# A change to a kernel

A Trainium2 kernel in raw Bass. Each change is traced through the code before it is run; then its result is given, and at the end why.

## The inputs

From the reference program:

~~~python
D_MODEL = 1024
BATCH = 1
SEQ = 128
DEPTH = 2
DEC_BATCH = 1
DEC_SEQ = 128
PAST_LEN = 128
F32 = jnp.float32
GRID_W = 64
HEAD_DIM = 64
HEADS_PER_GROUP = D_MODEL // (4 * HEAD_DIM)
MIX_WIDTH = 4 * HEADS_PER_GROUP * HEAD_DIM
WIN_HEADS = HEADS_PER_GROUP
WIN_KV_HEADS = WIN_HEADS // 2
WINDOW = 128
BLOCK = 128
DIFF_HEADS = HEADS_PER_GROUP
DIFF_HALF = HEAD_DIM // 2
MLA_HEADS = HEADS_PER_GROUP
MLA_Q_RANK = 3 * D_MODEL // 16
MLA_KV_RANK = D_MODEL // 8
MLA_NOPE = HEAD_DIM
MLA_ROPE = HEAD_DIM // 2
MLA_VDIM = HEAD_DIM
NA_HEADS = HEADS_PER_GROUP
NA_ROWS = 8
NA_COLS = 16
D_FF = ((8 * D_MODEL // 3 + 127) // 128) * 128
N_EXPERTS = 8
TOP_K = 2
D_FF_EXPERT = 7 * D_MODEL // 2
ROPE_THETA = 10000.0
EPS = 1e-6
NEG_INF = -1e30
DENSE_KEY_LIMIT = 2048
Q_BLOCK = 128
IN_WIDTH = sum(IN_SIZES)
kernel_name = 'hybrid_diffusion_parallel_heads_step'
~~~

The reference program's inputs, by name, type and shape:

~~~text
x_prompt: float32 [1, 128, 1024]
x_sample: float32 [1, 128, 1024]
cache_win_k: float32 [1, 2, 2, 128, 64]
cache_win_v: float32 [1, 2, 2, 128, 64]
cache_diff_k: float32 [1, 2, 4, 128, 64]
cache_diff_v: float32 [1, 2, 4, 128, 64]
cache_mla_ckv: float32 [1, 2, 128, 128]
cache_mla_kpe: float32 [1, 2, 128, 32]
cache_na_k: float32 [1, 2, 4, 128, 64]
cache_na_v: float32 [1, 2, 4, 128, 64]
c: float32 [1, 1024]
c_ctx: float32 [1024]
w_ada: float32 [2, 1024, 6144]
b_ada: float32 [2, 6144]
norm_mix_pre: float32 [2, 1024]
norm_mix_post: float32 [2, 1024]
norm_ffn_pre: float32 [2, 1024]
norm_ffn_post: float32 [2, 1024]
w_in: float32 [2, 1024, 2400]
w_o: float32 [2, 1024, 1024]
win_sink: float32 [2, 4]
diff_lq1: float32 [2, 32]
diff_lk1: float32 [2, 32]
diff_lq2: float32 [2, 32]
diff_lk2: float32 [2, 32]
diff_subln: float32 [2, 64]
mla_q_norm: float32 [2, 192]
mla_kv_norm: float32 [2, 128]
mla_wuq: float32 [2, 192, 384]
mla_wukv: float32 [2, 128, 512]
na_rpb: float32 [2, 4, 15, 31]
ffn_w_gate: float32 [1, 1024, 2816]
ffn_w_up: float32 [1, 1024, 2816]
ffn_w_down: float32 [1, 2816, 1024]
moe_router: float32 [1, 1024, 8]
moe_w_gate: float32 [1, 8, 1024, 3584]
moe_w_up: float32 [1, 8, 1024, 3584]
moe_w_down: float32 [1, 8, 3584, 1024]
~~~

## The kernel

This version passes the check below. Parts that the changes do not touch are left out, as marked.

~~~python
import math
from contextlib import ExitStack
import numpy as np
import concourse.bass as bass
from concourse import mybir
F32 = mybir.dt.float32
F32R = mybir.dt.float32r
I32 = mybir.dt.int32
ALU = mybir.AluOpType
ACT = mybir.ActivationFunctionType
AX = mybir.AxisListType.X
P = 128
D = 1024
KT = D // P
DEPTH = 2
EPS = 1e-6
GRID_W = 64
HD = 64
NA_COLS = 16
RPB_R, RPB_C = 15, 31
IN_W = 2400
FF = 2816
# ... lines 23 to 29 stand in the diff
WIN_N = 480
NWIN = IN_W // WIN_N
NFF = FF // 256
NJ = FE // 512
# ... lines 34 to 36 left out
C_COS64, C_SIN64, C_COS32, C_SIN32, C_REV8, C_NEGH, C_SEL = 768, 832, 896, 928, 960, 968, 970
C_N = C_SEL + 2
# ... lines 39 to 48 left out
def constants():
# ... lines 50 to 60 left out
    for width, cc, sc in ((64, C_COS64, C_SIN64), (32, C_COS32, C_SIN32)):
# ... lines 62 to 67 left out
            c[:, sc + o:sc + o + h] = np.concatenate([-np.sin(ang), np.sin(ang)], 1)
    c[:, C_REV8:C_REV8 + 8] = 8 - np.arange(8)
    for s in range(2):
# ... lines 71 to 85 stand in the diff
    return FFN_U + 3 * NFF if which else wo_u(l, 1) + 2
def bcast_row(src, l, n, parts=P):
    return bass.AP(tensor=src.tensor, offset=l * n, ap=[[0, parts], [1, n]])
def program(nc, ins, outs):
    (x_prompt, x_sample, cwk, cwv, cdk, cdv, cckv, ckpe, cnk, cnv, c_lat, c_ctx, w_ada, b_ada,
     n_mix_pre, n_mix_post, n_ffn_pre, n_ffn_post, w_in, w_o, win_sink, lq1, lk1, lq2, lk2, subln,
     q_norm, kv_norm, wuq_d, wukv_d, rpb, fwg, fwu, fwd, router, mwg, mwu, mwd, consts) = ins
    (y_prompt, y_sample, nwk, nwv, ndk, ndv, nckv, nkpe, nnk, nnv) = outs
    with ExitStack() as ctx:
        def sb(name, shape, dt=F32):
            return ctx.enter_context(nc.sbuf_tensor(name, shape, dt))
        def sem(name):
            return ctx.enter_context(nc.semaphore(name))
        raw = sb("raw", [P, NRAW, UNIT])
        w_hi = sb("w_hi", [P, NSPL, UNIT], F32R)
        w_lo = sb("w_lo", [P, NSPL, UNIT], F32R)
        cst = sb("cst", [P, C_N])
        x = sb("x", [P, 2, D])
# ... lines 104 to 111 stand in the diff
        gcol = sb("gcol", [P, 4, DEPTH, KT])
        stat = sb("stat", [P, 144])
        par = sb("par", [P, R_N])
        small = sb("small", [P, 256])
        otmp = sb("otmp", [P, 256])
# ... lines 117 to 156 left out
        rows_g = region[0:64, 9256:9384]
        rows_b = region[0:96, 9384:9512]
# ... lines 159 to 162 left out
        ps = ctx.enter_context(nc.psum_tensor("ps", [P, 8, 512], F32))
        def ident(n=P):
            return cst[0:n, C_ID:C_ID + n]
        def h_of(l, which):
            return hT if which else hTn
        raw_in = [sem(f"raw_in{i}") for i in range(NRAW)]
        hi_done, lo_done, hi_used, used = sem("hi_done"), sem("lo_done"), sem("unit_hi_used"), sem("unit_used")
        in_cst, in_c, in_g = sem("in_cst"), sem("in_c"), sem("in_g")
        in_x = [sem("in_x0"), sem("in_x1")]
        in_rtr = sem("in_rtr")
# ... lines 173 to 179 stand in the diff
        csq, crs = sem("c_sq"), sem("c_rstd")
        cnorm = sem("c_norm")
        m_done = sem("moe_done")
        qr_ready = sem("qr_ready")
        prep_mm = [sem("prep_mm0"), sem("prep_mm1")]
        prep_evac = [sem("prep_evac0"), sem("prep_evac1")]
        scores, sm_bias, probs_ready, pT, pt_evac, o_mm, o_evac = (sem(n) for n in ("scores", "softmax_bias", "probs_ready", "probs_T", "probs_T_evac", "o_mm", "o_evac"))
        sink_d, sink_e = sem("sink_arg"), sem("sink_exp")
        lam_s, lam_e = sem("lam_sums"), sem("lam_exp")
        dsq, drs, o_ready, oT, o_hi, o_lo = (sem(n) for n in ("diff_sq", "diff_rstd", "o_ready", "o_T", "o_hi", "o_lo"))
        psq, prs, gb, gbs, x_upd = (sem(n) for n in ("post_sq", "post_rstd", "gate_bcast", "gate_bcast_sbuf", "x_updated"))
        f_sil, f_h, f_T, f_hi, f_lo = (sem(n) for n in ("ffn_silu", "ffn_h", "ffn_hT", "ffn_h_hi", "ffn_h_lo"))
        r_mm, r_rowT, r_row, r_diff, r_exp, r_pos, r_ready = (sem(n) for n in ("rt_logits", "rt_rows", "rt_rows_evac", "rt_diff", "rt_exp", "rt_pos", "rt_ready"))
        m_pick, m_gath, m_xhi, m_xlo, m_pw, m_bT, m_back = (sem(n) for n in ("moe_pick", "moe_gather", "moe_x_hi", "moe_x_lo", "moe_pick_w", "moe_back_T", "moe_back"))
        m_sil, m_h, m_T, m_hi, m_lo = (sem(n) for n in ("moe_silu", "moe_h", "moe_hT", "moe_h_hi", "moe_h_lo"))
        m_y0, m_y1, m_c, m_acc = (sem(n) for n in ("moe_y_half0", "moe_y_half1", "moe_comb", "moe_acc"))
        out_ctx = [sem("out_ctx0"), sem("out_ctx1")]
        out_x = sem("out_x")
# ... lines 198 to 205 stand in the diff
            return P * (1 + s)
        def prep_copies(s, step, b):
            nk, k = nk_of(s), keys[s]
            def halves(i, src):
# ... lines 210 to 234 left out
        def proj_copies(s, j):
            src = ps[:, 2 + 2 * (j % 2) + s, :]
# ... lines 237 to 239 left out
            return [(proj[s][:, 0:256].rearrange("p (r g d) -> p r g d", r=2, g=2),
                     src[:, 0:256].rearrange("p (g r d) -> p r g d", r=2, g=2)),
                    (proj[s][:, 256:WIN_N], src[:, 256:WIN_N])]
        def score_view(s):
            if s == 0:
# ... lines 245 to 251 stand in the diff
            return w_lo[:, c % NSPL, n]
# ... lines 253 to 319 stand in the diff
            with sp.If(n > CAP):
                moe_pass(1)
            for s, y in ((0, y_prompt), (1, y_sample)):
                sp.wait_ge(x_upd, 7 + s)
                sp.dma_start(y[0], x[:, s, :]).then_inc(out_x, 16)
            sp.wait_ge(out_x, 32)
            for l in range(DEPTH):
                sp.wait_ge(out_ctx[l], NOUT)
        @block.gpsimd
        def _(pool):
            steps = [0]
            def link(i):
                steps[0] += 1
                i.then_inc(pool_step, 1)
                pool.wait_ge(pool_step, steps[0])
            pool.dma_start(rows_c[0:8, :], c_ctx.rearrange("(k n) -> k n", k=KT)).then_inc(in_c, 16)
            pool.dma_start(rows_c[8:16, :], c_lat[0].rearrange("(k n) -> k n", k=KT)).then_inc(in_c, 16)
            pool.dma_start(cst[:, :], consts).then_inc(in_cst, 16)
            pool.dma_start(x[:, 0, :], x_prompt[0]).then_inc(in_x[0], 16)
            pool.dma_start(x[:, 1, :], x_sample[0]).then_inc(in_x[1], 16)
            for i, v in enumerate((n_mix_pre, n_mix_post, n_ffn_pre, n_ffn_post)):
                pool.dma_start(rows_g[16 * i:16 * i + 16, :], v.rearrange("l (k n) -> (l k) n", k=KT)).then_inc(in_g, 16)
            pool.dma_start(rows_b, b_ada.rearrange("l (k n) -> (l k) n", n=P)).then_inc(in_g, 16)
# ... lines 343 to 360 left out
            def layer_loads(l):
# ... lines 362 to 374 left out
                for i in range(2):
                    src = wuq_d[l, 96 * i:96 * i + 96, :].rearrange("p (h d) -> p h d", h=4)
# ... lines 377 to 379 left out
                src = wukv_d[l].rearrange("p (h d) -> p h d", h=4)
# ... lines 381 to 385 left out
                for qr in range(2):
                    for kr in range(2):
                        first = (l * 4 * RPB_R + kr - qr + 7) * RPB_C - (GRID_W - 1) + NA_COLS - 1
# ... lines 389 to 391 left out
            def context_outputs(l):
                pool.wait_ge(win_evac[0], NWIN * (l + 1))
# ... lines 394 to 399 left out
            for l in range(DEPTH):
# ... lines 401 to 406 left out
                for s in range(2):
# ... lines 408 to 412 left out
                    pool.tensor_tensor(stat[:, o + 4:o + 6], stat[:, o + 2:o + 4],
                                       cst[:, C_NEGH:C_NEGH + 1].to_broadcast([P, 2]), ALU.pow).then_inc(crs, 1)
# ... lines 415 to 427 left out
            post(1, 1)
        @block.scalar
# ... lines 430 to 441 stand in the diff
                split[0] = max(split[0], end)
            steps = [0]
            def link(i):
                steps[0] += 1
                i.then_inc(act_step, 1)
# ... lines 447 to 458 stand in the diff
                    if q < 2:
                        act.wait_ge(in_x[s], 16)
# ... lines 461 to 463 left out
                for s in range(2):
                    q = 4 * l + 2 * which + s
                    act.wait_ge(nrs, q + 1)
                    act.activation(xn[:, s, :], x[:, s, :], ACT.Copy, scale=stat[:, 3 * q + 2:3 * q + 3]).then_inc(nxn, 1)
            def norm_hi(l, which):
                for s in range(2):
                    act.wait_ge(nh, 4 * l + 2 * which + s + 1)
                    act.activation(x_hi[:, s, :], h_of(l, which)[s], ACT.Copy).then_inc(nhi, 1)
# ... lines 472 to 478 left out
            def exps(l, i):
# ... lines 480 to 483 left out
                for h in range(4):
                    src = probs[:, s, h, 0:nk] if biased else score_view(s)[:, h, :]
# ... lines 486 to 491 left out
            def post_sq(l, which):
                for s in range(2):
                    q = 4 * l + 2 * which + s
                    if q < 6:
                        act.wait_ge(used, y_end(l, which))
                        src, dst = ps[:, 2 + 2 * s:4 + 2 * s, :], junk.rearrange("p (a b) -> p a b", a=2)
                    else:
                        src, dst = acc[s], junk
# ... lines 500 to 506 left out
            def ffn():
# ... lines 508 to 535 left out
            def moe(p):
# ... lines 537 to 543 left out
                def y_half(e):
                    act.wait_ge(used, 42 * e + (b + 42))
                    act.activation(y_sb[:, 0:512], ps[:, 2, :], ACT.Copy).then_inc(m_y0, 1)
                def expert(e, first):
                    n0 = 7 * e + 56 * p
                    hi(7 * e, b)
                    hi(7 * e, b + 1)
                    if not first:
                        y_half(e - 1)
                    for k in range(2, 6):
                        hi(7 * e, b + k)
                    silu(42 * e + (b + 4))
                    hi(7 * e, b + 6)
                    act.wait_ge(m_bT, e + (8 * p + 1))
                    if not first:
                        act.wait_ge(m_c, 2 * e + 16 * p)
                    elif p:
                        act.wait_ge(m_c, 16 * p)
                    act.activation(back, ps[:, 1, 0:256].rearrange("p (s c) -> p s c", s=2), ACT.Copy).then_inc(m_back, 1)
                    h_round(n0)
                    for k in range(3, 6):
                        hi(7 * e, b + 4 + k)
                    silu(42 * e + (b + 8))
                    with act.Fori(2, NJ) as j:
                        for k in range(3):
                            hi(7 * e + (j - 1), b + 4 + k)
                        h_round(n0 + j - 1)
                        for k in range(3, 6):
                            hi(7 * e + (j - 1), b + 4 + k)
                        silu(42 * e + 6 * j + (b + 2))
                    hi(7 * e, b + 40)
                    hi(7 * e, b + 41)
                    h_round(n0 + (NJ - 1))
                    gathered_hi(e + (9 * p + 1))
                gathered_hi(9 * p)
                expert(0, True)
                with act.Fori(1, NE) as e:
# ... lines 581 to 592 stand in the diff
                    act.wait_ge(out_ctx[l - 1], NOUT)
                for j in range(NWIN):
                    split_to(win_u(l, j) + 3)
                    act.wait_ge(used, win_end(l, j))
                    for dst, src in proj_copies(0, j):
                        last = act.activation(dst, src, ACT.Copy)
                    last.then_inc(win_evac[0], 1)
                act.wait_ge(win_evac[0], NWIN * (l + 1))
                for s in range(2):
                    if s:
                        act.wait_ge(win_evac[1], NWIN * (l + 1))
# ... lines 604 to 607 left out
                    if s == 0:
                        act.activation(kp4[0].rearrange("p (h d) -> p h d", h=4),
                                       proj[0][:, KPE:KPE + 32].unsqueeze(1).to_broadcast([P, 4, 32]), ACT.Copy).then_inc(kp4_ready[0], 1)
                act.wait_ge(lam_s, l + 1)
# ... lines 612 to 651 stand in the diff
            n = act.value_load(flag[0:1, 0:1], min_val=0, max_val=2 * P)
            with act.If(n > CAP):
# ... lines 654 to 659 left out
        def _(dve):
            steps, split = [0], [0]
            def link(i):
                steps[0] += 1
                i.then_inc(dve_step, 1)
                dve.wait_ge(dve_step, steps[0])
            def lo(t, c):
                dve.wait_ge(hi_done, 6 * t + (c + 1))
# ... lines 668 to 695 stand in the diff
                    link(dve.tensor_tensor(mtmp[:, :, :], src, b2(bcol[:, l, k, :], 2), ALU.add))
# ... lines 697 to 703 stand in the diff
                    dve.tensor_tensor(gdiag(4 * l + 2 * which + s).rearrange("p (k n) -> p k n", k=KT),
                                      cst[:, C_ID:C_ID + P].unsqueeze(1).to_broadcast([P, KT, P]), b2(g, P),
                                      ALU.mult).then_inc(diag_ready, 1)
# ... lines 707 to 719 stand in the diff
                    dve.wait_ge(nhi, 4 * l + 2 * which + s + 1)
                    dve.tensor_sub(x_lo[:, s, :], h_of(l, which)[s], x_hi[:, s, :]).then_inc(nlo, 1)
# ... lines 722 to 735 left out
            def prep(l, k):
# ... lines 737 to 740 left out
                if step == "BM":
                    mask = cst[:, C_MASK:C_MASK + P].unsqueeze(1).to_broadcast([P, 4, P])
                    dve.tensor_tensor(bm.rearrange("p (h k) -> p h k", h=4), ps[:, b, :].rearrange("p (h k) -> p h k", h=4),
                                      mask, ALU.add).then_inc(prep_evac[1], 1)
# ... lines 745 to 763 left out
            def soft_pre(l, i):
# ... lines 765 to 768 left out
                mx, nb = sm[:, s, 0:4], sm[:, s, 4:8]
# ... lines 770 to 827 left out
            def ffn():
# ... lines 829 to 901 left out
            def moe(p):
# ... lines 903 to 917 left out
                def expert(e, first):
                    n0 = 7 * e + 56 * p
                    lo(7 * e, b)
                    lo(7 * e, b + 1)
                    if not first:
                        y_half(e - 1)
                    for k in range(2, 5):
                        lo(7 * e, b + k)
                    if not first:
                        accumulate(e - 1)
                    lo(7 * e, b + 5)
                    hidden(n0)
                    lo(7 * e, b + 6)
                    lo(7 * e, b + 7)
                    h_rest(n0)
                    dve.wait_ge(m_bT, e + (8 * p + 1))
                    dve.wait_ge(m_gath, e + (9 * p + 1))
                    picks(p, e + 1)
                    lo(7 * e + 1, b + 2)
                    lo(7 * e + 1, b + 3)
                    hidden(n0 + 1)
                    with dve.Fori(2, NJ) as j:
                        for k in range(3):
                            lo(7 * e + (j - 1), b + 4 + k)
                        h_rest(n0 + j - 1)
                        for k in range(3, 6):
                            lo(7 * e + (j - 1), b + 4 + k)
                        hidden(n0 + j)
                    lo(7 * e, b + 40)
                    lo(7 * e, b + 41)
                    h_rest(n0 + (NJ - 1))
                    gathered_lo(e + (9 * p + 1))
                picks(p, 0)
                gathered_lo(9 * p)
                expert(0, True)
                with dve.Fori(1, NE) as e:
                    expert(e, False)
                y_half(NE - 1)
                accumulate(NE - 1)
# ... lines 957 to 969 stand in the diff
                    for dst, src in proj_copies(1, j):
                        last = dve.tensor_copy(dst, src)
                    last.then_inc(win_evac[1], 1)
                dve.wait_ge(win_evac[1], NWIN * (l + 1))
# ... lines 974 to 992 left out
                for i in range(2):
                    o = R_LAM + 64 * i
                    last = dve.tensor_tensor_reduce(out=xn[:, 1, 512 + 32 * i:544 + 32 * i], in0=par[:, o:o + 32], in1=par[:, o + 32:o + 64],
                                                    scale=1.0, scalar=0.0, op0=ALU.mult, op1=ALU.add, accum_out=lam[:, i:i + 1])
                last.then_inc(lam_s, 1)
                dve.wait_ge(lam_e, l + 1)
                link(dve.scalar_tensor_tensor(out=lam[:, 4:5], in0=lam[:, 3:4], scalar=-lam_init, in1=lam[:, 2:3],
                                              op0=ALU.add, op1=ALU.subtract))
# ... lines 1001 to 1020 stand in the diff
                    o4 = xn[:, s, 256:512].rearrange("p (h d) -> p h d", h=4)
                    st = 80 + 12 * n
                    link(dve.tensor_tensor(o4, o4, b2(stat[:, st:st + 4], HD), ALU.mult))
                    dve.tensor_tensor(o4, o4, par[:, R_SUB:R_SUB + 64].unsqueeze(1).to_broadcast([P, 4, HD]),
                                      ALU.mult).then_inc(o_ready, 1)
                for s in range(2):
                    dve.wait_ge(o_hi, 2 * l + s + 1)
# ... lines 1028 to 1037 stand in the diff
                    ffn()
                    residual(0, 1)
            route()
# ... lines 1041 to 1049 left out
        def _(pe):
            def products(t, c, tiles):
                pe.wait_ge(hi_done, 6 * t + (c + 1))
# ... lines 1053 to 1055 left out
                last.then_inc(hi_used, 1)
                pe.wait_ge(lo_done, 6 * t + (c + 1))
                for out, xh, xl, w, start, stop in tiles:
                    last = pe.matmul(out, xh, split_lo(c, w), start=False, stop=stop, skip_group_check=True)
                last.then_inc(used, 1)
            def xcols(s, k):
                return x_hi[:, s, P * k:P * k + P], x_lo[:, s, P * k:P * k + P]
            pe.wait_ge(in_cst, 16)
# ... lines 1064 to 1088 stand in the diff
                for s in range(2):
                    q = 4 * l + 2 * which + s
                    if q >= 2:
                        pe.wait_ge(gbs, q - q % 2)
                    pe.wait_ge(nxn, q + 1)
                    for k in range(KT):
                        last = pe.transpose(ps[:, 2 * s + k // 4, cols(k % 4, P)], xn[:, s, cols(k, P)], ident())
                    last.then_inc(nT, 1)
            def gates(l, which, s):
                q = 4 * l + 2 * which + s
                pe.wait_ge(diag_ready, q + 1)
# ... lines 1100 to 1104 left out
            def prep(l, k):
                for s in range(2):
# ... lines 1107 to 1112 left out
                    elif k == 0:
                        pe.wait_ge(win_evac[s], NWIN * (l + 1))
# ... lines 1115 to 1218 left out
            def attention(l):
                for k in range(np_(1)):
# ... lines 1221 to 1237 stand in the diff
                    if s == 0:
                        pe.wait_ge(pt_evac, 10 * (l + 1))
                    else:
                        pe.wait_ge(o_evac, 10 * (l + 1))
# ... lines 1242 to 1247 stand in the diff
                for j in range(2):
                    for h in range(2):
                        tiles = [(ps[:, 2 + 2 * s + j, :], *xcols(s, 4 * h + k), cols(k, 512), h == 0 and k == 0, h == 1 and k == 3)
# ... lines 1251 to 1308 left out
            def moe(p):
# ... lines 1310 to 1342 left out
                def expert(e, first):
                    n0 = 7 * e + 56 * p
                    pe.wait_ge(m_xhi, e + (9 * p + 1))
                    pe.wait_ge(m_xlo, e + (9 * p + 1))
                    pe.wait_ge(m_sil, n0 + 1)
                    gate_up(7 * e, b, 0)
                    pe.wait_ge(m_h, n0 + 1)
                    gate_up(7 * e, b + 2, 1)
                    if not first:
                        combine(e - 1)
                    for t in range(2):
                        last = pe.transpose(ps[:, 1, cols(t, P)], pickw[:, t, :], ident())
                    last.then_inc(m_bT, 1)
                    pe.wait_ge(m_sil, n0 + 2)
                    gate_up(7 * e, b + 4, 0)
                    hidden_T(n0)
                    gate_up(7 * e + 1, b, 1)
                    if not first:
                        pe.wait_ge(m_acc, 2 * e + 16 * p)
                    elif p:
                        pe.wait_ge(m_acc, 16 * p)
                    down(7 * e + 1, b + 2, n0, first=True)
                    with pe.Fori(2, NJ) as j:
                        pe.wait_ge(m_sil, n0 + j + 1)
                        gate_up(7 * e + (j - 1), b + 4, 0)
                        hidden_T(n0 + j - 1)
                        gate_up(7 * e + j, b, 1)
                        down(7 * e + j, b + 2, n0 + j - 1)
                    hidden_T(n0 + (NJ - 1))
                    gather(e + 1)
                    down(7 * e, b + 40, n0 + (NJ - 1), final=True)
# ... lines 1374 to 1378 left out
                expert(0, True)
                with pe.Fori(1, NE) as e:
# ... lines 1381 to 1403 stand in the diff
                for j in range(NWIN):
                    if j >= 2:
                        for s in range(2):
                            pe.wait_ge(win_evac[s], NWIN * l + j - 1)
# ... lines 1408 to 1413 left out
                ada(l, 20)
                ada(l, 21)
# ... lines 1416 to 1422 stand in the diff
                    pe.wait_ge(f_lo, NFF)
                    pe.wait_ge(f_h, NFF)
# ... lines 1425 to 1453 left out
~~~

## The check

Each version is built for the chip and then run in the instruction-level simulator with its race detector on. The run must end, and the outputs must be finite and agree with the reference within bounds. A version can fail by a data race, a semaphore race, a deadlock, NaN or inf, wrong values, a read of memory that it has not written, or a refusal by the build. The simulator fills memory that was never written with NaN and refuses most reads of bytes that still belong to an earlier tile.

## Change 1, to the kernel above

~~~diff
--- before.py
+++ after.py
@@ -23,7 +23,6 @@
 NE = 8
 FE = 3584
 QR = 192
-CM = 72
 UNIT = 2048
 NRAW = 6
 NSPL = 2
@@ -71,15 +70,40 @@
         c[s, C_SEL + s] = c[s + 2, C_SEL + s] = 1.0
     c[:, C_NEGH] = -0.5
     return c
-BASE = [0, 38 + 3 * NFF]
-FFN_U = BASE[0] + 38
-MOE_U = BASE[1] + 38
-def ada_u(l, c):
-    return BASE[l] + 2 * c + (0 if c < 4 else 2 * NWIN if c < 10 else 2 * NWIN + 4)
+def stream():
+    units = []
+    for l in range(DEPTH):
+        if l == 0:
+            units += [("ada", 0, n) for n in (4, 5, 6, 7, 0, 1, 2, 3)]
+            units += [("win", 0, n) for n in range(2 * NWIN)]
+        else:
+            units += [("win", 1, 0), ("win", 1, 1)]
+            units += [("ada", 1, n) for n in (4, 5, 6, 7, 0, 1, 2, 3)]
+            units += [("win", 1, n) for n in range(2, 2 * NWIN)]
+        units += [("ada", l, n) for n in range(8, 15)]
+        units += [("wo", l, 0), ("wo", l, 1)]
+        units += [("ada", l, n) for n in range(15, 20)]
+        units += [("wo", l, 2), ("wo", l, 3)]
+        units += [("ada", l, n) for n in range(20, 24)]
+        if l == 0:
+            units += [("ffn", 0, n) for n in range(3 * NFF)]
+    return units
+STREAM = stream()
+ADA = [u for u in STREAM if u[0] == "ada"]
+SPLIT = [u for u in STREAM if u[0] != "ada"]
+AT = {u: r for r, u in enumerate(STREAM)}
+FFN_R, FFN_U = AT["ffn", 0, 0], SPLIT.index(("ffn", 0, 0))
+MOE_R, MOE_U = len(STREAM), len(SPLIT)
+def raw_of(c):
+    return AT[SPLIT[c]] if c < MOE_U else c - MOE_U + MOE_R
+def ada_end(l, n):
+    return ADA.index(("ada", l, n)) + 1
+def section_end(l, k):
+    return max(ada_end(l, 4 * k + i) for i in range(4))
 def win_u(l, j):
-    return BASE[l] + 8 + 2 * j
+    return SPLIT.index(("win", l, 0)) + 2 * j
 def wo_u(l, j):
-    return BASE[l] + 20 + 2 * NWIN + 2 * j
+    return SPLIT.index(("wo", l, 0)) + 2 * j
 def win_end(l, j):
     return win_u(l, j) + 2
 def y_end(l, which):
@@ -104,8 +128,7 @@
         xn = sb("xn", [P, 2, D])
         x_hi = sb("x_hi", [P, 2, D], F32R)
         x_lo = sb("x_lo", [P, 2, D], F32R)
-        cond = sb("cond", [P, KT, CM], F32R)
-        mrow = sb("mrow", [4, D])
+        cond = sb("cond", [P, KT, 2])
         mod = sb("mod", [P, DEPTH, 6, KT, 2])
         mtmp = sb("mtmp", [P, KT, 2])
         bcol = sb("bcol", [P, DEPTH, 6, KT])
@@ -173,7 +196,7 @@
         in_layer = [sem("in_layer0"), sem("in_layer1")]
         cond_T, cond_ready = sem("cond_T"), sem("cond_ready")
         qz_zero, cond_silu, init_T, init_cols = sem("qz_zero"), sem("cond_silu"), sem("init_T"), sem("init_cols")
-        row_evac, col_mm, mod_ready, diag_ready = sem("row_evac"), sem("col_mm"), sem("mod_ready"), sem("gate_diag_ready")
+        ada_used, mod_ready, diag_ready = sem("ada_unit_used"), sem("mod_ready"), sem("gate_diag_ready")
         nsq, nrs, nxn, nT, nh, nhi, nlo = (sem(n) for n in ("norm_sq", "norm_rstd", "norm_rows", "norm_T", "norm_h", "norm_hi", "norm_lo"))
         win_evac = [sem("win_evac0"), sem("win_evac1")]
         roped, kp4_ready = sem("roped"), [sem("kp4_ready0"), sem("kp4_ready1")]
@@ -198,8 +221,9 @@
         pool_step, act_step, dve_step = sem("pool_step"), sem("act_step"), sem("dve_step")
         NOUT = 8 * 16
         N_LAYER = (6 + 2 + 6 + 8 + 4) * 16
-        def ada_ps(k):
-            return ps[:, 6, 64 + 16 * k:80 + 16 * k]
+        def ada_ps(l, k):
+            o = 64 + 16 * (6 * l + k)
+            return ps[:, 6, o:o + 16]
         def np_(s):
             return len(PREP[s])
         def nk_of(s):
@@ -245,7 +269,7 @@
                 return ps[:, 2, :].rearrange("p (h k) -> p h k", h=4)
             return ps[:, 4:6, :].rearrange("p a (b k) -> p (a b) k", b=2)
         def width(u):
-            return 4 * WIN_N if any(win_u(l, 0) <= u < win_u(l, NWIN) for l in range(DEPTH)) else UNIT
+            return 4 * WIN_N if u < MOE_U and SPLIT[u][0] == "win" else UNIT
         def split_hi(c, n):
             return w_hi[:, c % NSPL, n]
         def split_lo(c, n):
@@ -253,67 +277,112 @@
         block = ctx.enter_context(nc.Block())
         @block.sync
         def _(sp):
-            def load(u, slot, dst, src):
-                if not (isinstance(u, int) and u < NRAW):
-                    sp.wait_ge(lo_done, u - NRAW + 1)
+            def slot_free(r):
+                if r < NRAW:
+                    return
+                before = STREAM[r - NRAW] if r - NRAW < MOE_R else None
+                if before is None:
+                    sp.wait_ge(lo_done, r - NRAW - MOE_R + MOE_U + 1)
+                elif before[0] == "ada":
+                    sp.wait_ge(ada_used, ada_end(*before[1:]))
+                else:
+                    sp.wait_ge(lo_done, SPLIT.index(before) + 1)
+            def fetch(slot, dst, src):
                 sp.dma_start(dst, src).then_inc(raw_in[slot], 16)
-            def load_k(u, src, rows0, cols, col0=0):
-                dst = raw[:, u % NRAW, 0:4 * cols].rearrange("p (k n) -> p k n", k=4)
-                load(u, u % NRAW, dst, src[rows0:rows0 + 512, col0:col0 + cols].rearrange("(k p) n -> p k n", p=P))
-            def ada(l, c):
-                for h in range(2):
-                    load_k(ada_u(l, c) + h, w_ada[l], 512 * h, 512, 512 * c)
-            for l in range(DEPTH):
-                for c in range(4):
-                    ada(l, c)
-                for j in range(NWIN):
-                    for h in range(2):
-                        load_k(win_u(l, j) + h, w_in[l], 512 * h, WIN_N, WIN_N * j)
-                for c in range(4, 10):
-                    ada(l, c)
-                for j in range(2):
-                    for h in range(2):
-                        load_k(wo_u(l, j) + h, w_o[l], 512 * h, 512, 512 * j)
-                for c in range(10, 12):
-                    ada(l, c)
-                if l == 0:
-                    def ffn_gu(u, slot, w, f):
-                        load(u, slot, raw[:, slot, :].rearrange("p (k n) -> p k n", k=KT),
-                             w[0, :, bass.ds(256 * f, 256)].rearrange("(k p) n -> p k n", p=P))
-                    def ffn_d(u, slot, f):
-                        load(u, slot, raw[:, slot, :].rearrange("p (t n) -> p t n", t=2),
-                             fwd[0, bass.ds(256 * f, 256), :].rearrange("(t p) n -> p t n", p=P))
-                    ffn_gu(FFN_U, FFN_U % NRAW, fwg, 0)
-                    ffn_gu(FFN_U + 1, (FFN_U + 1) % NRAW, fwu, 0)
-                    with sp.Fori(0, (NFF - 1) // 2) as i:
-                        for k in range(2):
-                            u, s0 = 6 * i + (FFN_U + 2 + 3 * k), FFN_U + 2 + 3 * k
-                            ffn_gu(u, s0 % NRAW, fwg, 2 * i + (k + 1))
-                            ffn_gu(u + 1, (s0 + 1) % NRAW, fwu, 2 * i + (k + 1))
-                            ffn_d(u + 2, (s0 + 2) % NRAW, 2 * i + k)
-                    ffn_d(FFN_U + 3 * NFF - 1, (FFN_U + 3 * NFF - 1) % NRAW, NFF - 1)
-            def moe_gu(u, slot, w, e, j, h):
-                load(u, slot, raw[:, slot, :].rearrange("p (k n) -> p k n", k=4),
-                     w[0, bass.ds(e, 1), 512 * h:512 * h + 512, bass.ds(512 * j, 512)]
-                     .rearrange("a (k p) n -> p (a k) n", p=P))
-            def moe_d(u, slot, e, j, h):
-                load(u, slot, raw[:, slot, :].rearrange("p (t n) -> p t n", t=2),
-                     mwd[0, bass.ds(e, 1), bass.ds(512 * j + 256 * h, 256), :]
-                     .rearrange("a (t p) n -> p (a t) n", p=P))
+            def rows4(r, src, rows0, cols, col0):
+                slot_free(r)
+                fetch(r % NRAW, raw[:, r % NRAW, 0:4 * cols].rearrange("p (k n) -> p k n", k=4),
+                      src[rows0:rows0 + 512, col0:col0 + cols].rearrange("(k p) n -> p k n", p=P))
+            def ffn_gu(slot, w, f):
+                fetch(slot, raw[:, slot, :].rearrange("p (k n) -> p k n", k=KT),
+                      w[0, :, bass.ds(256 * f, 256)].rearrange("(k p) n -> p k n", p=P))
+            def ffn_d(slot, f):
+                fetch(slot, raw[:, slot, :].rearrange("p (t n) -> p t n", t=2),
+                      fwd[0, bass.ds(256 * f, 256), :].rearrange("(t p) n -> p t n", p=P))
+            def ffn_unit(n):
+                slot_free(FFN_R + n)
+                slot, f, k = (FFN_R + n) % NRAW, (n + 1) // 3, (n + 1) % 3
+                if n < 2:
+                    ffn_gu(slot, (fwg, fwu)[n], 0)
+                elif n == 3 * NFF - 1:
+                    ffn_d(slot, NFF - 1)
+                elif k < 2:
+                    ffn_gu(slot, (fwg, fwu)[k], f)
+                else:
+                    ffn_d(slot, f - 1)
+            for r, (what, l, n) in enumerate(STREAM[:FFN_R]):
+                if what == "ada":
+                    rows4(r, w_ada[l], 512 * (n % 2), 512, 512 * (n // 2))
+                elif what == "win":
+                    rows4(r, w_in[l], 512 * (n % 2), WIN_N, WIN_N * (n // 2))
+                else:
+                    rows4(r, w_o[l], 512 * (n % 2), 512, 512 * (n // 2))
+            for n in range(8):
+                ffn_unit(n)
+            with sp.Fori(1, (NFF - 1) // 2) as i:
+                for k in range(2):
+                    for q in range(3):
+                        n = 2 + 3 * k + q
+                        sp.wait_ge(lo_done, 6 * i + (FFN_U + n - NRAW + 1))
+                        slot = (FFN_R + n) % NRAW
+                        if q < 2:
+                            ffn_gu(slot, (fwg, fwu)[q], 2 * i + (k + 1))
+                        else:
+                            ffn_d(slot, 2 * i + k)
+            ffn_unit(3 * NFF - 1)
+            for r, (what, l, n) in list(enumerate(STREAM))[FFN_R + 3 * NFF:]:
+                if what == "ada":
+                    rows4(r, w_ada[l], 512 * (n % 2), 512, 512 * (n // 2))
+                elif what == "win":
+                    rows4(r, w_in[l], 512 * (n % 2), WIN_N, WIN_N * (n // 2))
+                else:
+                    rows4(r, w_o[l], 512 * (n % 2), 512, 512 * (n // 2))
+            def moe_gu(slot, w, e, j, h):
+                fetch(slot, raw[:, slot, :].rearrange("p (k n) -> p k n", k=4),
+                      w[0, bass.ds(e, 1), 512 * h:512 * h + 512, bass.ds(512 * j, 512)]
+                      .rearrange("a (k p) n -> p (a k) n", p=P))
+            def moe_d(slot, e, j, h):
+                fetch(slot, raw[:, slot, :].rearrange("p (t n) -> p t n", t=2),
+                      mwd[0, bass.ds(e, 1), bass.ds(512 * j + 256 * h, 256), :]
+                      .rearrange("a (t p) n -> p (a t) n", p=P))
             def moe_pass(p):
                 b = MOE_U + p * 42 * NE
-                with sp.Fori(0, NE) as e:
+                def free(t, c):
+                    sp.wait_ge(lo_done, 6 * t + (c - NRAW + 1))
+                def expert(e, first):
                     for k, w in ((0, mwg), (2, mwu)):
                         for h in range(2):
-                            moe_gu(42 * e + (b + k + h), (b + k + h) % NRAW, w, e, 0, h)
-                    with sp.Fori(1, NJ) as j:
+                            if first:
+                                slot_free(raw_of(b + k + h))
+                            else:
+                                free(7 * e, b + k + h)
+                            moe_gu(raw_of(b + k + h) % NRAW, w, e, 0, h)
+                    def block(j, first):
                         for k, w in ((0, mwg), (2, mwu)):
                             for h in range(2):
-                                moe_gu(42 * e + 6 * j + (b - 2 + k + h), (b + 4 + k + h) % NRAW, w, e, j, h)
+                                c = b + 4 + k + h
+                                if first:
+                                    slot_free(raw_of(c))
+                                else:
+                                    free(7 * e + (j - 1), c)
+                                moe_gu(raw_of(c) % NRAW, w, e, j, h)
                         for h in range(2):
-                            moe_d(42 * e + 6 * j + (b + 2 + h), (b + 8 + h) % NRAW, e, j - 1, h)
+                            c = b + 8 + h
+                            if first:
+                                slot_free(raw_of(c))
+                            else:
+                                free(7 * e + (j - 1), c)
+                            moe_d(raw_of(c) % NRAW, e, j - 1, h)
+                    if first:
+                        block(1, True)
+                    with sp.Fori(2 if first else 1, NJ) as j:
+                        block(j, False)
                     for h in range(2):
-                        moe_d(42 * e + (b + 40 + h), (b + 40 + h) % NRAW, e, NJ - 1, h)
+                        free(7 * e, b + 40 + h)
+                        moe_d(raw_of(b + 40 + h) % NRAW, e, NJ - 1, h)
+                expert(0, True)
+                with sp.Fori(1, NE) as e:
+                    expert(e, False)
             moe_pass(0)
             sp.wait_ge(r_ready, 1)
             n = sp.value_load(flag[0:1, 0:1], min_val=0, max_val=2 * P)
@@ -430,12 +499,13 @@
         def _(act):
             split = [0]
             def hi(t, c):
-                act.wait_ge(raw_in[c % NRAW], 16 * t + 16 * (c // NRAW + 1))
+                r = raw_of(c)
+                act.wait_ge(raw_in[r % NRAW], 16 * t + 16 * (r // NRAW + 1))
                 n = c - NSPL + 1
                 if n > 0:
                     act.wait_ge(hi_used, 6 * t + n)
                     act.wait_ge(lo_done, 6 * t + n)
-                act.activation(split_hi(c, slice(0, width(c))), raw[:, c % NRAW, 0:width(c)], ACT.Copy).then_inc(hi_done, 1)
+                act.activation(split_hi(c, slice(0, width(c))), raw[:, r % NRAW, 0:width(c)], ACT.Copy).then_inc(hi_done, 1)
             def split_to(end):
                 for u in range(split[0], end):
                     hi(0, u)
@@ -447,12 +517,6 @@
                 act.wait_ge(act_step, steps[0])
             act.wait_ge(in_c, 32)
             act.activation(rows_s, rows_c, ACT.Silu).then_inc(cond_silu, 1)
-            def rows(l, c):
-                n = 6 * l + c // 2
-                if c % 2 == 0 and n:
-                    act.wait_ge(col_mm, n)
-                act.wait_ge(used, ada_u(l, c) + 2)
-                act.activation(mrow[:, 512 * (c % 2):512 * (c % 2) + 512], ps[0:4, 7, :], ACT.Copy).then_inc(row_evac, 1)
             def norm_rows(l, which):
                 for s in range(2):
                     q = 4 * l + 2 * which + s
@@ -581,12 +645,7 @@
                     expert(e, False)
                 y_half(NE - 1)
             for l in range(DEPTH):
-                if l == 0:
-                    split_to(2)
                 norm_rows(l, 0)
-                for c in range(4):
-                    split_to(ada_u(l, c) + 3)
-                    rows(l, c)
                 split_to(win_u(l, 0) + 2)
                 norm_hi(l, 0)
                 if l:
@@ -612,40 +671,26 @@
                 act.activation(lam[:, 2:4], lam[:, 0:2], ACT.Exp).then_inc(lam_e, 1)
                 for k in range(np_(0)):
                     prep(l, k)
-                    if k in (3, 5, 7):
-                        split_to(ada_u(l, 4) + (k + 1) // 2)
-                    if k == 6:
-                        rows(l, 4)
-                split_to(ada_u(l, 6) + 1)
-                rows(l, 5)
                 for i in range(10):
                     exps(l, i)
-                    if i in (2, 4, 6, 8):
-                        rows(l, 5 + i // 2)
-                    if i < 7:
-                        split_to(ada_u(l, 6) + i + 2)
-                split_to(wo_u(l, 1))
+                    if i in (6, 8):
+                        split_to(wo_u(l, 0) + i // 2 - 2)
                 for s in range(2):
                     act.wait_ge(oT, 2 * l + s + 1)
                     act.activation(x_hi[:, s, :].rearrange("p (a b) -> p a b", a=2), ps[:, 4 * s:4 * s + 2, :],
                                    ACT.Copy).then_inc(o_hi, 1)
                 split_to(wo_u(l, 1) + 1)
                 gate_rows(l, 0, 0)
-                split_to(ada_u(l, 11))
+                split_to(wo_u(l, 2))
                 post_sq(l, 0)
                 gate_rows(l, 0, 1)
-                rows(l, 10)
                 norm_rows(l, 1)
-                split_to(ada_u(l, 12))
                 if l == 0:
                     norm_hi(l, 1)
-                rows(l, 11)
-                if l == 0:
                     ffn()
                     post_sq(0, 1)
                     gate_rows(0, 1, 0)
                     gate_rows(0, 1, 1)
-                    split_to(ada_u(1, 1))
             route()
             moe(0)
             act.wait_ge(r_ready, 1)
@@ -668,28 +713,25 @@
                 if c >= NSPL:
                     dve.wait_ge(used, 6 * t + (c - NSPL + 1))
                 n = slice(0, width(c))
-                dve.tensor_sub(split_lo(c, n), raw[:, c % NRAW, n], split_hi(c, n)).then_inc(lo_done, 1)
+                dve.tensor_sub(split_lo(c, n), raw[:, raw_of(c) % NRAW, n], split_hi(c, n)).then_inc(lo_done, 1)
             def split_to(end):
                 for u in range(split[0], end):
                     lo(0, u)
                 split[0] = max(split[0], end)
             def b2(v, n):
                 return v.unsqueeze(2).to_broadcast([P, v.shape[1], n])
-            dve.memset(cond[:, :, :].bitcast(F32), 0.0).then_inc(cond_ready, 1)
-            dve.wait_ge(cond_ready, 1)
             dve.wait_ge(cond_T, 1)
-            cT = ps[:, 6, 0:16].rearrange("p (s k) -> p k s", s=2)
-            link(dve.tensor_copy(cond[:, :, 0:2], cT))
-            dve.tensor_sub(cond[:, :, 2:4], cT, cond[:, :, 0:2]).then_inc(cond_ready, 1)
+            dve.tensor_copy(cond[:, :, :], ps[:, 6, 0:16].rearrange("p (s k) -> p k s", s=2)).then_inc(cond_ready, 1)
             def init_columns():
                 dve.wait_ge(init_T, 1)
                 dve.tensor_copy(gcol[:, :, :, :], ps[:, 6, 256:320].rearrange("p (a l k) -> p a l k", a=4, l=DEPTH))
                 dve.tensor_copy(bcol[:, :, :, :], ps[:, 6, 384:480].rearrange("p (l a k) -> p l a k", l=DEPTH, a=6)).then_inc(init_cols, 1)
                 dve.wait_ge(init_cols, 1)
+            sections = [0]
             def section(l, k):
-                n = 6 * l + k
-                dve.wait_ge(col_mm, n + 1)
-                src = ada_ps(k).rearrange("p (k s) -> p k s", s=2)
+                sections[0] += 1
+                dve.wait_ge(ada_used, section_end(l, k))
+                src = ada_ps(l, k).rearrange("p (k s) -> p k s", s=2)
                 if k % 3 == 0:
                     dve.tensor_tensor(mod[:, l, k, :, :], src, b2(bcol[:, l, k, :], 2), ALU.add).then_inc(mod_ready, 1)
                 else:
@@ -697,7 +739,7 @@
                     g = gcol[:, {1: 0, 2: 1, 4: 2, 5: 3}[k], l, :]
                     dve.scalar_tensor_tensor(out=mod[:, l, k, :, :], in0=mtmp[:, :, :], scalar=1.0 if k % 3 == 1 else 0.0,
                                              in1=b2(g, 2), op0=ALU.add, op1=ALU.mult).then_inc(mod_ready, 1)
-                dve.wait_ge(mod_ready, n + 1)
+                dve.wait_ge(mod_ready, sections[0])
             def diagonals(l, which):
                 for s in range(2):
                     g = mod[:, l, 3 * which + 2, :, s]
@@ -707,13 +749,17 @@
             def norm_cols(l, which):
                 if which:
                     dve.wait_ge(out_ctx[l], NOUT)
+                h = [h_of(l, which)[s].rearrange("p (k t) -> p k t", k=KT) for s in range(2)]
                 for s in range(2):
                     q = 4 * l + 2 * which + s
-                    h = h_of(l, which)[s].rearrange("p (k t) -> p k t", k=KT)
                     dve.wait_ge(nT, q + 1)
-                    link(dve.tensor_tensor(h, ps[:, 2 * s:2 * s + 2, :].rearrange("p a (b t) -> p (a b) t", t=P),
-                                           b2(mod[:, l, 3 * which + 1, :, s], P), ALU.mult))
-                    dve.tensor_tensor(h, h, b2(mod[:, l, 3 * which, :, s], P), ALU.add).then_inc(nh, 1)
+                    last = dve.tensor_tensor(h[s], ps[:, 2 * s:2 * s + 2, :].rearrange("p a (b t) -> p (a b) t", t=P),
+                                             b2(mod[:, l, 3 * which + 1, :, s], P), ALU.mult)
+                link(last)
+                if not which:
+                    section(l, 0)
+                for s in range(2):
+                    dve.tensor_tensor(h[s], h[s], b2(mod[:, l, 3 * which, :, s], P), ALU.add).then_inc(nh, 1)
                 if (l, which) == (1, 1):
                     return
                 for s in range(2):
@@ -957,13 +1003,12 @@
             for l in range(DEPTH):
                 lam_init = 0.8 - 0.6 * math.exp(-0.3 * l)
                 if l == 0:
-                    split_to(ada_u(0, 2))
                     init_columns()
-                split_to(ada_u(l, 2) + 2)
-                section(l, 0)
-                split_to(win_u(l, 0) + 2)
+                else:
+                    split_to(win_u(l, 0) + 2)
                 section(l, 1)
                 norm_cols(l, 0)
+                split_to(win_u(l, 0) + 2)
                 for j in range(NWIN):
                     split_to(win_u(l, j) + 3)
                     dve.wait_ge(used, win_end(l, j))
@@ -1001,20 +1046,15 @@
                 link(dve.tensor_scalar(par[:, R_SUB:R_SUB + 64], par[:, R_SUB:R_SUB + 64], 1.0 - lam_init, None, ALU.mult))
                 for k in range(np_(1)):
                     prep(l, k)
-                    if k in (3, 5, 7, 9):
-                        split_to(ada_u(l, 4) + (k + 1) // 2)
-                section(l, 2)
                 soft_pre(l, 0)
                 for i in range(10):
                     if i + 1 < 10:
                         soft_pre(l, i + 1)
                     soft_T(l, i)
-                    if i < 7:
-                        split_to(ada_u(l, 6) + i + 2)
-                    if i in (4, 8):
-                        section(l, 2 + i // 4)
+                    if i in (6, 8):
+                        split_to(wo_u(l, 0) + i // 2 - 2)
                     soft_out(l, i)
-                split_to(wo_u(l, 1))
+                section(l, 2)
                 for s in range(2):
                     n = 2 * l + s
                     dve.wait_ge(drs, n + 1)
@@ -1028,10 +1068,11 @@
                     dve.tensor_sub(x_lo[:, s, :].rearrange("p (a b) -> p a b", a=2), ps[:, 4 * s:4 * s + 2, :],
                                    x_hi[:, s, :].rearrange("p (a b) -> p a b", a=2)).then_inc(o_lo, 1)
                 diagonals(l, 0)
-                split_to(ada_u(l, 11))
+                split_to(wo_u(l, 2))
+                section(l, 3)
+                section(l, 4)
                 residual(l, 0)
                 norm_cols(l, 1)
-                split_to(ada_u(l, 12))
                 section(l, 5)
                 if l == 0:
                     diagonals(0, 1)
@@ -1064,25 +1105,16 @@
             pe.wait_ge(cond_silu, 1)
             pe.transpose(ps[:, 6, 0:16], rows_s, ident(16)).then_inc(cond_T, 1)
             def ada(l, n):
-                c, h = n // 2, n % 2
-                u, s = ada_u(l, c) + h, (ada_u(l, c) + h) % NSPL
-                if h == 0 and (l or c):
-                    pe.wait_ge(row_evac, 12 * l + c)
-                for part, ready in ((w_hi, hi_done), (w_lo, lo_done)):
-                    pe.wait_ge(ready, u + 1)
+                r, c, h = AT["ada", l, n], n // 2, n % 2
+                slot = r % NRAW
+                pe.wait_ge(raw_in[slot], 16 * (r // NRAW + 1))
+                for nb in range(4):
+                    o = 8 * (c % 2) + 2 * nb
                     for kt in range(4):
-                        last = pe.matmul(ps[0:CM, 7, :], cond[:, 4 * h + kt, :], part[:, s, 512 * kt:512 * kt + 512],
-                                         start=h == 0 and kt == 0 and part is w_hi, stop=h == 1 and kt == 3 and part is w_lo)
-                    last.then_inc(hi_used if part is w_hi else used, 1)
-            def columns(l, k):
-                n = 6 * l + k
-                pe.wait_ge(row_evac, 2 * n + 2)
-                if n:
-                    pe.wait_ge(mod_ready, n)
-                for kt in range(KT):
-                    last = pe.matmul(ada_ps(k)[:, 2 * kt:2 * kt + 2], mrow[0:4, P * kt:P * kt + P], cst[0:4, C_SEL:C_SEL + 2],
-                                     start=True, stop=True)
-                last.then_inc(col_mm, 1)
+                        last = pe.matmul(ada_ps(l, c // 2)[:, o:o + 2], raw[:, slot, 512 * kt + P * nb:512 * kt + P * nb + P],
+                                         cond[:, 4 * h + kt, :], start=h == 0 and kt == 0, stop=h == 1 and kt == 3,
+                                         skip_group_check=True)
+                last.then_inc(ada_used, 1)
             def cols(k, n):
                 return slice(n * k, n * k + n)
             def norm_T(l, which):
@@ -1221,17 +1253,16 @@
                     prep(l, k)
                     if k in (3, 5, 7, 9):
                         ada(l, 8 + (k - 3) // 2)
-                columns(l, 2)
                 item_scores(l, 0)
                 for i in range(10):
                     if i + 1 < 10:
                         item_scores(l, i + 1)
                     item_T(l, i)
-                    if i in (4, 8):
-                        columns(l, 2 + i // 4)
-                    if i < 8:
-                        ada(l, 12 + i)
+                    if i % 2 == 0:
+                        ada(l, 12 + i // 2)
                     item_out(l, i)
+                ada(l, 17)
+                ada(l, 18)
             def out_projection(l):
                 for s in range(2):
                     pe.wait_ge(o_ready, 2 * l + s + 1)
@@ -1242,6 +1273,7 @@
                     for k in range(KT):
                         last = pe.transpose(ps[:, 4 * s + k // 4, cols(k % 4, P)], xn[:, s, cols(k, P)], ident())
                     last.then_inc(oT, 1)
+                ada(l, 19)
                 pe.wait_ge(o_evac, 10 * (l + 1))
                 pe.wait_ge(o_hi, 2 * l + 2)
                 pe.wait_ge(o_lo, 2 * l + 2)
@@ -1381,23 +1413,25 @@
                     expert(e, False)
                 combine(NE - 1)
             for l in range(DEPTH):
-                if l:
+                if l == 0:
+                    pe.wait_ge(cond_ready, 1)
+                    for n in (4, 5, 6, 7):
+                        ada(0, n)
+                    pe.wait_ge(in_g, 80)
+                    pe.transpose(ps[:, 6, 256:320], rows_g, ident(64))
+                    pe.transpose(ps[:, 6, 384:480], rows_b, ident(96)).then_inc(init_T, 1)
+                    ada(0, 0)
+                    norm_T(0, 0)
+                    for n in (1, 2, 3):
+                        ada(0, n)
+                else:
                     gates(0, 1, 0)
                     gates(0, 1, 1)
-                if l == 0:
-                    pe.wait_ge(cond_ready, 2)
-                for n in range(8):
-                    ada(l, n)
-                    if n == 3 and l == 0:
-                        pe.wait_ge(in_g, 80)
-                        pe.transpose(ps[:, 6, 256:320], rows_g, ident(64))
-                        pe.transpose(ps[:, 6, 384:480], rows_b, ident(96)).then_inc(init_T, 1)
-                    if n == 4:
-                        if l == 0:
-                            pe.wait_ge(init_cols, 1)
-                        columns(l, 0)
-                norm_T(l, 0)
-                columns(l, 1)
+                    for n in (4, 5, 6, 7, 0):
+                        ada(1, n)
+                    norm_T(1, 0)
+                    for n in (1, 2, 3):
+                        ada(1, n)
                 for s in range(2):
                     pe.wait_ge(nhi, 4 * l + s + 1)
                     pe.wait_ge(nlo, 4 * l + s + 1)
@@ -1416,7 +1450,6 @@
                 norm_T(l, 1)
                 ada(l, 22)
                 ada(l, 23)
-                columns(l, 5)
                 if l == 0:
                     pe.wait_ge(mod_ready, 6)
                     dense()
~~~

### Trace

1. Hunks in order.
   - Constants: `CM` goes. `stream()` gives a raw order `STREAM`, and `SPLIT` numbers only the split units.
   - Buffers: `cond` becomes fp32 `[P, KT, 2]`; `mrow` goes.
   - Semaphores: `row_evac` and `col_mm` go; `ada_used` comes.
   - `ada_ps(l, k)` is 16 columns of PSUM bank 6 from 64 + 16(6l + k).
   - sync: `slot_free` replaces the single wait on `lo_done`; FFN and MoE loops are peeled.
   - scalar: `hi` uses `raw_of(c)`; `rows` goes.
   - vector: `lo` uses `raw_of`; `section` waits on `ada_used`; `norm_cols` takes section 0 inside.
   - tensor: `ada` multiplies raw weights straight into bank 6; `columns` goes; calls move.

2. Raw numbering. Layer 0 begins with ada 4, 5, 6, 7 at r = 0..3, ada 0..3 at r = 4..7, then win at r = 8. PE calls `ada` for 4, 5, 6, 7, 0, 1, 2, 3, so `ada_used` 1..8 matches `ADA` order. For r = 6, `slot_free` waits for `ada_used` ≥ 1, which is ada 4, the former tenant of slot 0. PE reads after `raw_in[0]` ≥ 16·(6//6 + 1) = 32. The count is right.

3. Could the stream stall in the middle? From ada 8 at offset 0: 8..14 are offsets 0..6, wo 0 and 1 are 7 and 8, ada 15..19 are 9..13, wo 2 and 3 are 14 and 15, ada 20..23 are 16..19. Ada 18 needs offset 6 (ada 14, issued at i = 4). Ada 19 needs offset 7 (wo 0), whose `lo` comes at i = 6 through `split_to(wo_u(l, 0) + 1)`. Wo 1's split needs `used` only up to the win units. Ada 20 needs offset 10, ada 16. No cycle is visible here.

4. FFN. The loop wait is `6 * i + (FFN_U + n - NRAW + 1)`. For i = 1, n = 2, unit 8 has slot partner unit 2, and the wait is FFN_U + 3, which is unit 2 split. NFF = 11, so i = 1..4 covers units 8..31, and `ffn_unit(32)` is the last. The plain loads cover 0..7. That closes by count.

5. MoE. First trips use `slot_free(raw_of(c))`; later trips wait on `lo_done` 6t + c - 5, the unit six before in both numberings because no ada unit lies there. In `hi`, 16t for 6t units is one slot revolution.

6. Operands of the new matmul. Stationary `raw[:, slot, 512 * kt + P * nb : ... + P]` is fp32 `[128, 128]`, moving `cond[:, 4 * h + kt, :]` is fp32 `[128, 2]`. The output is 128 partitions by 2 columns in one bank. Both dtypes agree, and every raw byte read was loaded by a 4 × 512 unit. `cond` is written wholly by one `tensor_copy` before `cond_ready` 1, on which PE waits. The cond columns are (k, s). Highest `ada_ps` column is 64 + 16·12 = 256, below the init transposes at 256 and 384.

7. Does the accumulation hold? The loops are nb outside, kt inside, with `start=h == 0 and kt == 0`. Take section 1, c = 2: ada(0, 4) has h = 0 and ada(0, 5) has h = 1; o = 0, 2, 4, 6.
   - ada(0, 4), nb = 0: kt = 0 starts, kt = 1..3 add into columns 80..81.
   - nb = 1: kt = 0 starts at columns 82..83. The Trainium skill's PSUM page says that such a first matmul clears the written bits of the whole 2 KiB bank on the quadrants it writes, not just its columns. All four quadrants are written, so columns 80..81 lose their bits though they keep their data.
   - nb = 2 and nb = 3 clear again. After ada(0, 4) only columns 86..87 have bits set.
   - ada(0, 5), nb = 0, kt = 0: `start` is False, and the bit of 80..81 is clear, so the product overwrites the sum of rows 0..511. Then kt = 1..3 add. The same happens for nb = 1 and nb = 2. Only nb = 3 adds to its first half.

8. Could anything set these bits between? Ada(0, 5) follows ada(0, 4) immediately on PE, and only a write of columns 80..85 could set them. No line does so. `skip_group_check=True` waives a check; it does not alter the bits. For ada(0, 0) then `norm_T` then ada(0, 1), the transposes go to banks 0..3, so bank 6 stays as it was. Three quarters of each 512-column chunk therefore holds only the second half of K = 1024.

9. Effect: `section` adds `bcol` to these finite sums and forms shift, scale and gate in `mod`. Half of the contraction is missing in 768 of 1024 columns of every section, in both layers. The outputs stay finite and go far off.

10. Bank 6 ordering. The removed `columns` carried `pe.wait_ge(mod_ready, n)` and the caller carried `pe.wait_ge(init_cols, 1)`. Now ada(0, 0) writes bank 6 columns 64..71 with nothing ordering it after DVE's `init_columns` read of 256..479. Similarly ada(l, 17) and ada(l, 18) may run beside `section(l, 2)`. Bytes are disjoint because each (l, k) has its own columns, but the bank is shared; the PSUM page calls such overlap a collision. Actual overlap depends on timing: ada(0, 0) also awaits its 1 MiB load, while the DVE copy is short. This is a possible fault.

11. Vector. `norm_cols` links only the second multiply; the s = 0 multiply precedes it on the same in-order queue, and `section(l, 0)` adds more waits before the adds. `section(0, 0)` needs `ada_used` 8, and PE reaches ada 3 after `norm_T` without needing `nh`, so no cycle arises. `mod_ready` by `sections[0]` reaches 6 for layer 0, as `pe.wait_ge(mod_ready, 6)` needs.

12. Weighing. The lost half sums occur on every schedule and give finite wrong modulation. The bank-6 overlap is a real second candidate, a possible collision. Deadlock and refusal find no support. The forecast is wrong values.

Verdict before the run: it gives wrong values (chance of passing: 4 in 100).

### Result

The version failed with a data race.

~~~text
PsumBankConflict: PSUM bank conflict (core 0): DVE READ(ps) and the earlier PE WRITE(ps) both use PSUM bank 6, partitions 0-31, and nothing orders them: the earlier instruction is PE instruction #77 and engine DVE is only synchronized with PE instructions through #67.
Prior Instruction I-3669 :  PE Matmult out=[dt.float32@ps_set+3140:[[4096, 128], [1, 2]]] in=[dt.float32@cond_set+2:[[16, 128], [1, 2]], dt.float32@raw_set+8960:[[12288, 128], [1, 128]]] start_tensor_calc=False stop_tensor_calc=False tile_size=(128, 128) tile_position=(0, 0) 
Current Instruction I-2055 : DVE TensorCopy wait:S[init_T]>=1 out=[dt.float32@gcol_set:[[64, 128], [1, 64]]] in=[dt.float32@ps_set+3328:[[4096, 128], [1, 64]]] 
~~~

## Trying a fix

Step 10 found it: PE instruction #77 is the `ada(0, 0)` matmul into columns 68..69 (+3140), DVE's copy reads from 256 (+3328), and DVE knows PE only through #67. The same gap surrounds `section` reads; step 7's lost bits need mending too. Bank 7, formerly `ada`'s, is free.

~~~diff
--- before.py
+++ after.py
@@ -224,5 +224,5 @@
         def ada_ps(l, k):
             o = 64 + 16 * (6 * l + k)
-            return ps[:, 6, o:o + 16]
+            return ps[:, 7, o:o + 16]
         def np_(s):
             return len(PREP[s])
@@ -1055,5 +1055,4 @@
                         split_to(wo_u(l, 0) + i // 2 - 2)
                     soft_out(l, i)
-                section(l, 2)
                 for s in range(2):
                     n = 2 * l + s
@@ -1068,8 +1067,8 @@
                     dve.tensor_sub(x_lo[:, s, :].rearrange("p (a b) -> p a b", a=2), ps[:, 4 * s:4 * s + 2, :],
                                    x_hi[:, s, :].rearrange("p (a b) -> p a b", a=2)).then_inc(o_lo, 1)
+                for k in (4, 2, 3):
+                    section(l, k)
                 diagonals(l, 0)
                 split_to(wo_u(l, 2))
-                section(l, 3)
-                section(l, 4)
                 residual(l, 0)
                 norm_cols(l, 1)
@@ -1113,5 +1112,5 @@
                     for kt in range(4):
                         last = pe.matmul(ada_ps(l, c // 2)[:, o:o + 2], raw[:, slot, 512 * kt + P * nb:512 * kt + P * nb + P],
-                                         cond[:, 4 * h + kt, :], start=h == 0 and kt == 0, stop=h == 1 and kt == 3,
+                                         cond[:, 4 * h + kt, :], start=h == 0 and nb == 0 and kt == 0, stop=h == 1 and kt == 3,
                                          skip_group_check=True)
                 last.then_inc(ada_used, 1)
@@ -1421,4 +1420,5 @@
                     pe.transpose(ps[:, 6, 256:320], rows_g, ident(64))
                     pe.transpose(ps[:, 6, 384:480], rows_b, ident(96)).then_inc(init_T, 1)
+                    pe.wait_ge(mod_ready, 1)
                     ada(0, 0)
                     norm_T(0, 0)
@@ -1428,6 +1428,8 @@
                     gates(0, 1, 0)
                     gates(0, 1, 1)
-                    for n in (4, 5, 6, 7, 0):
+                    for n in (4, 5, 6, 7):
                         ada(1, n)
+                    pe.wait_ge(mod_ready, 7)
+                    ada(1, 0)
                     norm_T(1, 0)
                     for n in (1, 2, 3):
@@ -1446,4 +1448,5 @@
                 attention(l)
                 out_projection(l)
+                pe.wait_ge(mod_ready, 6 * l + 5)
                 ada(l, 20)
                 ada(l, 21)
@@ -1451,6 +1454,6 @@
                 ada(l, 22)
                 ada(l, 23)
+                pe.wait_ge(mod_ready, 6 * (l + 1))
                 if l == 0:
-                    pe.wait_ge(mod_ready, 6)
                     dense()
                     pe.wait_ge(f_lo, NFF)
~~~

Bank 7 separates `ada` from the init transposes. Section 4 is read first, after ada 19, so sections 2 and 3 are covered; PE waits for reads before ada 0 and 20 and after 23, and `nlo` covers section 0. One start per chunk keeps the half sums. The waits look free of cycles, since `ada(l, 19)` precedes the output products. The main risks are left-out users of bank 7 and stream faults not yet reached. Chance of passing: 75 in 100.

The patched version deadlocked.

~~~text
DeadlockException: Deadlock detected!
simulate(): machine quiescent with 17 timeline(s) still parked — deadlock:
  Core 0: ACT waits for SP, SP waits for PE, PE waits for ACT.
  The program has branches, so an instruction said to be still to come may never run.
  Core 0: ACT is stuck at I-937 (EventSemaphore, just before kernel.py:508): raw_in1 (Sem101) is 64 and must be >= 80. SP I-97 (DMACopy, kernel.py:291) would add 16, but c
~~~

### A second try, on top of the first

The first fault no longer shows; an older deadlock does, which the race had hidden. ACT needs 80 on `raw_in1`, where 64 is reached: five loads of slot 1, so r = 25. Eight ada, ten win and seven ada units come before it, so r = 25 is wo 0, split unit 10. The last window turn, j = 4, calls `split_to(win_u(l, j) + 3)`, whose end 11 takes in unit 10. SP's load of r = 25 needs `ada_used` for r = 19, ada 9. PE runs ada 9 at prep k = 5, after its `win_evac` wait, but ACT evacuates only after the split. The old numbering let that look-ahead reach an ada unit; the change made it wo 0. The look-ahead must stop at `wo_u(l, 0)`, in DVE's twin line too.

~~~diff
--- before.py
+++ after.py
@@ -652,5 +652,5 @@
                     act.wait_ge(out_ctx[l - 1], NOUT)
                 for j in range(NWIN):
-                    split_to(win_u(l, j) + 3)
+                    split_to(min(win_u(l, j) + 3, wo_u(l, 0)))
                     act.wait_ge(used, win_end(l, j))
                     for dst, src in proj_copies(0, j):
@@ -1011,5 +1011,5 @@
                 split_to(win_u(l, 0) + 2)
                 for j in range(NWIN):
-                    split_to(win_u(l, j) + 3)
+                    split_to(min(win_u(l, j) + 3, wo_u(l, 0)))
                     dve.wait_ge(used, win_end(l, j))
                     for dst, src in proj_copies(1, j):
~~~

Both engines now evacuate the last window block before any wo unit. Wo 0 and wo 1 are split at i = 6 and 8, when PE has passed ada 9 and 10, so their slots come free; ada 19 needs only wo 0's split. Layer 1 follows the same order. What remains at risk is later code not yet run: the FFN and MoE stream counts, left-out users of bank 7, and the waits before ada 20. Chance of passing: 76 in 100.

The patched version passed the check.

The run confirms both hunks together, though not on a chip, and the conflict is cured by real order. The layer 1 wait after `ada(l, 23)` and the start change were not tested alone. `ada(l, 0)` no longer runs ahead of section 1's read. "Bank 7 … is free" guessed at left-out lines. "Ada 19 needs only wo 0's split" holds for its slot alone: SP loads in order, so the earlier loads must find their slots free too, up to the one that waits for ada 14. For the same reason SP stood in the deadlock at r = 24, waiting for ada 8, before it could come to r = 25 and the wait for ada 9.

## Why change 1 failed

The rule comes from the message and from the Trainium skill's PSUM page: two engines on one bank and quadrant at once collide, even at different addresses. Before the change, `ada` wrote bank 7, and `columns(l, 0)` wrote bank 6 only after `pe.wait_ge(init_cols, 1)`. Later `columns` calls waited on `mod_ready`.

A chip would be harmed whenever the accesses overlap: an error is raised and the reads mostly return wrong data.

The second fault has its own rule: a look-ahead counted in split units may not reach a unit whose load, or any load that SP issues before it, needs a raw slot freed only by work that waits for the present step. Before the change, the unit after the last window unit was an ada unit, and its slot came free from window units already split.

The trace in hindsight. Step 10 found the exact pair but called it only possible, because "Actual overlap depends on timing". The checker asks whether anything orders the two, and nothing printed does, so the race was certain to be reported if reached. Step 12 then ranked it below wrong values, which can only be judged after the run ends.

The fault of step 7 is real by the PSUM page, though no run showed it. The patched version removes it with `start=h == 0 and nb == 0 and kt == 0`.

Step 3 is false where it saw no cycle. It put wo 0's split at i = 6 and overlooked the look-ahead of the window loop, and the second run deadlocked there. So step 12's claim that a deadlock finds no support is false as well. Step 6 calls 256 the highest `ada_ps` column; it is the end of the range, the highest column is 255, and the columns are still disjoint.

To carry over. When a change moves matmul output into a PSUM bank that another engine reads or writes on the same quadrant, or drops a wait that guarded such a bank, look for an ordering line between the pair; disjoint columns and likely timing do not close it. When it also renumbers a stream, recount what every look-ahead now reaches.
